# A change to a kernel

A Trainium2 kernel in raw Bass. Each change is traced through the code before it is run; then its result is given, and at the end why.

## The inputs

From the reference program:

~~~python
D_MODEL = 1024
BATCH = 1
SEQ = 256
DEPTH = 2
HEAD_DIM = 64
HGRN_WIDTH = D_MODEL // 4
HGRN_HEADS = HGRN_WIDTH // HEAD_DIM
HGRN_KEY_DIM = HEAD_DIM
HGRN_VAL_DIM = HEAD_DIM
HGRN_KEY_WIDTH = HGRN_HEADS * HGRN_KEY_DIM
HGRN_CHUNK = 64
ATTN_WIDTH = 3 * D_MODEL // 8
ATTN_HEADS = ATTN_WIDTH // HEAD_DIM
DILATED_PAIRS = ((128, 1), (512, 4), (2048, 16))
ATTN_BLOCK = 128
NUM_BUCKETS = 32
MAX_DISTANCE = 2048
SSM_WIDTH = D_MODEL - HGRN_WIDTH - ATTN_WIDTH
SSM_HEADS = SSM_WIDTH // HEAD_DIM
SSM_GROUPS = 2
SSM_STATE = 128
SSM_CONV = 4
SSM_CHUNK = 64
SSM_CONV_CH = SSM_WIDTH + 2 * SSM_GROUPS * SSM_STATE
MIX_WIDTH = HGRN_WIDTH + ATTN_WIDTH + SSM_WIDTH
IN_SIZES = (HGRN_KEY_WIDTH, HGRN_KEY_WIDTH, HGRN_WIDTH, HGRN_WIDTH, ATTN_WIDTH, ATTN_WIDTH, ATTN_WIDTH, SSM_WIDTH, SSM_CONV_CH, SSM_HEADS)
IN_COLS = 2 * HGRN_KEY_WIDTH + 2 * HGRN_WIDTH + 3 * ATTN_WIDTH + SSM_WIDTH + SSM_CONV_CH + SSM_HEADS
PEER_HEADS = 8
PEER_NKEYS = 128
PEER_DKEY = 128
def setup_inputs(seed=0):
    out = dict(first_inputs(seed))
    for name, value in second_inputs(seed + 1).items():
        if name != "x":
            out[name + "_2"] = value
    return out
def setup_inputs(seed=0):
    import zlib
    import numpy as np
    out = dict(_drawn_inputs(seed))
    spreads = {}
    factors = {'hgrn_norm_w': 5.056,
     'q_norm_w': 8.0,
     'k_norm_w': 8.0,
     'rel_bias': 2.783,
     'ssm_d': 4.402,
     'ffn_norm_w': 8.0,
     'ret_gn_2': 8.0,
     'sg_ln_2': 8.0,
     'norm_xa_2': 8.0,
     'norm_mem_2': 8.0,
     'norm_ffn_2': 3.745,
     'final_norm_2': 2.852}
    for name, (base, spread) in spreads.items():
        noise = np.random.default_rng([zlib.crc32(name.encode()), seed]).standard_normal(out[name].shape)
        drawn = base * np.exp(spread * noise) if base else spread * noise
        out[name] = jnp.asarray(drawn.astype(out[name].dtype))
    for name, factor in factors.items():
        out[name] = (out[name] * factor).astype(out[name].dtype)
    return out
~~~

## The kernel

This version passes the check below. Parts that the changes do not touch are left out, as marked.

~~~python
from collections import defaultdict
from contextlib import ExitStack, contextmanager
import numpy as np
import concourse.bass as bass
from concourse import mybir
ALU = mybir.AluOpType
ACT = mybir.ActivationFunctionType
AX = mybir.AxisListType
F32 = mybir.dt.float32
F32R = mybir.dt.float32r
U32 = mybir.dt.uint32
P = 128
T = 256
D = 1024
TT = T // P
KD = D // P
DEPTH = 2
# ... lines 18 to 27 left out
BUCKETS, MAX_DISTANCE = 32, 2048
REL = T + P - 1
NKEYS, TOPK, PEER_HEADS = 128, 16, 8
HC = PEER_HEADS * 2
CHUNK = 64
SPANS = [32, 16, 8, 4, 2, 1]
MASKED = [16, 8, 4, 2, 1]
# ... lines 35 to 40 stand in the diff
D_FF = 2816
KF = D_FF // P
HYBRID_BLOCKS = [
# ... lines 44 to 77 left out
N_HYBRID_CONST = 2 * (T + P) + REL + len(MASKED) * P
N_SECOND_CONST = 4 * (T + P) + 2 * TT * 32 + P
N_PHASE_CONST = max(N_HYBRID_CONST, N_SECOND_CONST)
class Steps:
    def __init__(self, before=None):
        self.known = before
        self.marks, self.per, self.turns, self.semaphores = {}, {}, {}, {}
# ... lines 85 to 101 stand in the diff
            self.path.append((name, i, base))
            self.counts = defaultdict(int)
            yield i
        for counted, n in self.counts.items():
            self.steps.per[name, counted] = n
            base[counted] += turns * n
        self.path.pop()
        self.counts = base
    def value(self, counted, loops, value, back=0):
        known = self.steps.known
        semaphore = self.steps.semaphores[counted]
        if known is None:
            return semaphore, 1
        mine = {name: i for name, i, _ in self.path}
        shared = [loop for loop, _ in loops if loop in mine]
        moving = []
        for loop, base in loops:
            per = known.per[loop, counted]
            value += base
            if loop in mine:
                moving.append((mine[loop], per))
            else:
                value += (known.turns[loop] - 1) * per
            if back and loop == shared[-1]:
                value -= back * per
        assert value > 0, (counted, loops, value)
        unit = 16 if counted.startswith("dma") else 1
        total = value * unit
        for i, per in moving:
            total = i * (per * unit) + total
        return semaphore, total
# ... lines 133 to 139 stand in the diff
def constants():
    p = np.arange(P)[:, None]
    common = np.zeros((P, N_COMMON), np.float32)
# ... lines 143 to 150 left out
    hybrid = np.zeros((P, N_HYBRID_CONST), np.float32)
# ... lines 152 to 164 left out
        at = 2 * (T + P) + REL + n * P
        hybrid[:, at:at + P] = (p // (2 * span) == t // (2 * span)) & (p // span % 2 == 0) & (t // span % 2 == 1)
    second = np.zeros((P, N_SECOND_CONST), np.float32)
    gamma = 1.0 - np.exp2(-5.0 - np.arange(RET_HEADS))
    for h in range(RET_HEADS):
        at = h * (T + P)
# ... lines 171 to 173 left out
    at = 4 * (T + P)
# ... lines 175 to 180 left out
def build(nc, dram, out, steps):
    ctx = ExitStack()
    with ctx:
        def sb(name, shape, dt=F32):
            return ctx.enter_context(nc.sbuf_tensor(name, shape, dt))
        for name in ("vector", "scalar", "tensor", "pool", "dma_w0", "dma_w1", "dma_down0", "dma_down1", "dma_up0",
                     "dma_up1", "dma_start", "dma_const", "dma_params", "dma_bias_out", "dma_bias_in", "dma_out"):
            steps.semaphores[name] = ctx.enter_context(nc.semaphore(name))
        X = sb("x_res", [P, TT, D])
        with nc.sbuf_tensor("h_t", [P, KD, T], F32) as HT:
            pass
# ... lines 192 to 202 stand in the diff
            HELD_HI, HELD_LO = (first.enter_context(nc.sbuf_tensor(n, [P, 2, T], F32R)) for n in ("held_hi", "held_lo"))
        GELU = sb("gelu", [P, 2, 512])
        COEF_HI, COEF_LO = sb("coef_hi", [P, 2, 512], F32R), sb("coef_lo", [P, 2, 512], F32R)
        KEYS = sb("keys", [P, P])
        with nc.sbuf_tensor("arena", [P, 32768], F32) as ARENA:
            pass
        with ExitStack() as feed:
            feed.enter_context(nc.sbuf_tensor("arena_front", [P, TT * D + N_SPAR + TT * D], F32))
            W_HI, W_LO = (feed.enter_context(nc.sbuf_tensor(n, [P, 2, 4096], F32R)) for n in ("w_hi", "w_lo"))
            FF_HI, FF_LO = (feed.enter_context(nc.sbuf_tensor(n, [P, KF, T], F32R)) for n in ("ff_hi", "ff_lo"))
        with nc.sbuf_tensor("mix_lo", [P, KD, T], F32R) as MIX_LO:
            pass
        with ExitStack() as mixing:
            mixing.enter_context(nc.sbuf_tensor("arena_before", [P, 32768 - 4 * QUARTER], F32))
            Q_HI, Q_LO = (mixing.enter_context(nc.sbuf_tensor(n, [P, 2, QUARTER], F32R)) for n in ("q_hi", "q_lo"))
# ... lines 218 to 224 stand in the diff
        IDENT, FLIP = COMMON[:, 0:P], COMMON[:, P:2 * P]
        IOTA, IOTA16 = COMMON[:, 2 * P:3 * P], COMMON[:, 3 * P:3 * P + 16]
        bias_rows = nc.dram_tensor("bias_rows", [AT_HEADS, REL], F32, kind="Internal").ap()
# ... lines 228 to 272 left out
        BESTI = BESTI.bitcast(U32)
        KI = split(KI.bitcast(U32), "p (c n) -> p c n", c=2)
# ... lines 275 to 282 stand in the diff
            KD * T)
        WSM, VN, YC, YCT = (ONE[:, n * 512:(n + 1) * 512] for n in range(4))
# ... lines 285 to 307 left out
        block = ctx.enter_context(nc.Block())
        def weight_block(sp, blocks, tag, l, j):
            name, k0, k, c0, w = blocks[j]
            if j >= 2:
                through = ("mm" if blocks is not SECOND_BLOCKS else "lo" if j - 2 >= FEED else
                           "lo3" if j - 2 in MIXED else "mm")
                sp.e.wait_ge(*sp.at(f"{tag}{j - 2}_{through}"))
            for half in range(2):
                if name == "w1w3":
                    src, kk, first = ("w1_2", "w3_2")[half], KD, 0
                    view = ring(j, 2 * KD, w)[:, half * KD:(half + 1) * KD, :]
                else:
                    src, kk = name, k // 2
                    first = half * kk
# ... lines 322 to 326 left out
                sp.e.dma_start(view, ap).then_inc(*sp.count(f"{tag}{j}_in" if half else None, f"dma_w{j % 2}"))
        def peer_block(sp, which, b, slot, l, name=None):
            n = 2 * D
            if which == "down":
                ap = bass.AP(tensor=dram["peer_down"].tensor, offset=l * (NKEYS * NKEYS * D) + b * (2 * P * D),
                             ap=[[D, P], [P * D, 2], [1, D]])
                view = RING[:, slot, 0:n].rearrange("p (j n) -> p j n", j=2)
            else:
                ap = bass.AP(tensor=dram["peer_up"].tensor, offset=l * (NKEYS * NKEYS * D) + b * (2 * D),
# ... lines 336 to 341 stand in the diff
            return f"outa_mm{b}" if u == 3 else f"outa_quarter{b}{u}"
        def block_size(j):
# ... lines 344 to 387 left out
        def product(pe, tag, blocks, j, kind, src, bank, free=(), first=True, last=True):
# ... lines 389 to 392 left out
            W = ring(j, k, w)
# ... lines 394 to 407 left out
            m.then_inc(*pe.count(f"{tag}{j}_mm"))
# ... lines 409 to 412 left out
        def product_piece(pe, blocks, j, kind, n):
            _, _, k, _, w = blocks[j]
            W, bank = ring(j, k, w), 2 * (j % 2)
            for kc in range(k):
# ... lines 417 to 420 left out
                else:
                    cw = min(P, w - n * P)
                    m = pe.e.matmul(PS[0:cw, bank + n // 2, (n % 2) * T:(n % 2 + 1) * T], W[:, kc, n * P:n * P + cw],
# ... lines 424 to 430 stand in the diff
                p.e.dma_start(HPAR[:, :], bass.AP(tensor=dram["hybrid_par"].tensor, offset=l * (P * N_HYBRID),
                                                  ap=[[N_HYBRID, P], [1, N_HYBRID]])) \
# ... lines 433 to 444 left out
        def hybrid_scalar(a, l):
# ... lines 446 to 537 left out
            for j in (10, 11):
                a.e.wait_ge(*a.at(f"h{j}_mm"))
                for b in range(2):
                    h = 4 * (j - 10) + 2 * b
                    a.e.activation(PQ[:, h:h + 2, :].rearrange("p h t -> p (h t)"), PS[:, 2 * (j % 2) + b, :],
                                   ACT.Copy).then_inc(*a.count(f"h{j}_ev" if b else None))
# ... lines 544 to 549 left out
            with a.loop("lead", BLOCKS // 8) as i:
                for b in range(2):
                    a.e.wait_ge(*a.at(f"lead_mm{b}"))
                    a.e.activation(ARENA[:, bass.ds(i * 1024 + (GATES + 512 * b), 512)], PS[:, 4 + b, :],
# ... lines 554 to 570 stand in the diff
            with a.loop("outa", BLOCKS // 8) as i:
                for b in range(2):
                    for u in range(4):
                        j, half = divmod(u, 2)
                        if half == 0:
                            a.e.wait_ge(*a.at(f"fold{b}"))
                            a.e.wait_ge(*a.at(quarter_done(1 - b, 2 * j + 1), back=1 - b))
                            a.e.activation(HELD_HI[:, j, :], ARENA[:, bass.ds(i * 1024 + (GATES + 512 * b + j * T), T)],
                                           ACT.Copy).then_inc(*a.count(f"held_hi{b}{j}"))
                        if u == 0:
                            a.e.wait_ge(*a.at(f"outa_in{b}", back=1))
                        a.e.wait_ge(*a.at(quarter_done(1 - b, u), back=1 - b))
                        a.e.activation(ROW_HI[:, u, :], raw("up", b)[:, u * 512:(u + 1) * 512], ACT.Copy) \
# ... lines 584 to 605 stand in the diff
                gelu(0, "gelu0")
                a.e.wait_ge(*a.at("down0"))
                high("down", 0, "down_hi0")
                a.e.wait_ge(*a.at("coef0"))
                a.e.wait_ge(*a.at("out0", back=1))
                coef_high(0, "coef_hi0")
                a.e.wait_ge(*a.at("up1", back=1))
                a.e.wait_ge(*a.at("out1", back=1))
                high("up", 1, "up_hi1")
                a.e.wait_ge(*a.at("act_in1"))
                a.e.wait_ge(*a.at("coef_lo1", back=1))
# ... lines 617 to 620 left out
                a.e.wait_ge(*a.at("out1", back=1))
# ... lines 622 to 643 left out
        def hybrid_tensor(pe, l):
# ... lines 645 to 653 left out
            def piece(j, n):
                i, last = block_pieces(HYBRID_BLOCKS[j])[n]
# ... lines 656 to 800 left out
            for t in range(TT):
                for h in range(PEER_HEADS):
                    for c in range(2):
                        r = 64 * c
# ... lines 805 to 854 stand in the diff
                m = pe.e.matmul(PS[:, b, :], KEYS[:, :], PHASE[:, 0:512], start=True, stop=False,
                                skip_group_check=True)
            with pe.loop("outa", BLOCKS // 8) as i:
                for b in range(2):
                    for u in range(4):
                        j, half = divmod(u, 2)
                        pe.e.wait_ge(*pe.at(f"held_lo{b}{j}"))
                        pe.e.wait_ge(*pe.at(f"row_lo{b}{u}"))
                        for n in range(4):
                            k, o = 4 * half + n, slice(n * P, (n + 1) * P)
                            hi, lo = ROW_HI[:, u, o], ROW_LO[:, half, o]
                            for w, x in ((hi, HELD_HI), (hi, HELD_LO), (lo, HELD_HI)):
# ... lines 867 to 878 stand in the diff
                        o = slice(j * D + kc * P, j * D + (kc + 1) * P)
                        passes = ((DOWN_HI, HT_HI), (DOWN_HI, HT_LO), (DOWN_LO, HT_HI))
                        for n, (w, x) in enumerate(passes):
# ... lines 882 to 897 left out
            with pe.loop("peer", BLOCKS // 4 - 1):
                pe.e.wait_ge(*pe.at("up_lo_first"))
                pe.e.wait_ge(*pe.at("down_lo1", back=1))
# ... lines 901 to 919 left out
            out_of_parts(1, last=True).then_inc(*pe.count("out_last1"))
# ... lines 921 to 928 left out
        def hybrid_vector(v, l):
            def bc(ap, n):
                return ap.unsqueeze(2).broadcast_to([P, ap.shape[1], n])
            def rstd(tag, n, width, src, dst):
                v.e.wait_ge(*v.mine())
                v.e.tensor_scalar(STAT[:, src:src + n], STAT[:, src:src + n], 1.0 / width, EPS, ALU.mult,
                                  ALU.add).then_inc(*v.count(f"{tag}_ms"))
# ... lines 936 to 938 left out
            v.e.wait_ge(*v.mine())
            v.e.memset(XB[:, :, 0:3], 0.0).then_inc(*v.count("hybrid_start"))
# ... lines 941 to 947 stand in the diff
            v.e.wait_ge(*v.at("h0_ev"))
            for c in range(2):
                v.e.tensor_scalar(FS[:, c, :], FS[:, c, :], STAT[:, 2 + c:3 + c], STAT[:, c:c + 1], ALU.mult,
                                  ALU.add).then_inc(*v.count())
            v.e.wait_ge(*v.mine())
            v.e.tensor_scalar(LOGF, FS.rearrange("p c t -> p (c t)"), TINY, None, ALU.max).then_inc(*v.count("forget"))
            v.e.tensor_scalar(KEY, FS, -1.0, 1.0, ALU.mult, ALU.add).then_inc(*v.count())
# ... lines 955 to 972 left out
            v.e.tensor_tensor(W64.rearrange("p c n s -> p (c n) s"), chunks[0],
                              chunks[0][:, :, CHUNK - 1:CHUNK].broadcast_to([P, 8, CHUNK]), ALU.subtract) \
# ... lines 975 to 980 stand in the diff
                                  PS[:, 4 + b, :].rearrange("p (h s) -> p h s", h=2),
                                  PHASE[:, 0:T].unsqueeze(1).broadcast_to([P, 2, T]), ALU.add).then_inc(*v.count())
# ... lines 983 to 1009 left out
            for n, span in enumerate(MASKED + [0]):
                at = 2 * (T + P) + REL + n * P
                mask = PHASE[:, at:at + P] if span else IDENT
                bank = 4 + 2 * (n % 2)
# ... lines 1014 to 1156 left out
                top_keys(v, t)
            choice_gates(v)
            v.e.wait_ge(*v.at("key_mm1"))
# ... lines 1160 to 1182 stand in the diff
                        j, half = divmod(u, 2)
                        if half == 0:
                            n = 2 * b + j
# ... lines 1186 to 1197 left out
                        else:
                            v.e.wait_ge(*v.at(quarter_done(1 - b, u + 2), back=1 - b))
                        v.e.tensor_tensor(ROW_LO[:, half, :], raw("up", b)[:, u * 512:(u + 1) * 512],
                                          ROW_HI[:, u, :].bitcast(F32), ALU.subtract) \
                            .then_inc(*v.count(f"row_lo{b}{u}"))
            def low(which, slot, name):
                hi, lo = (DOWN_HI, DOWN_LO) if which == "down" else (UP_HI, UP_LO)
                v.e.tensor_tensor(lo[:, slot, :], raw(which, slot), hi[:, slot, :].bitcast(F32), ALU.subtract) \
                    .then_inc(*v.count(name))
# ... lines 1207 to 1215 stand in the diff
            low("up", 0, "up_lo_first")
            def coef(b, n2, name):
                act = GELU[:, b, :].rearrange("p (j t) -> p j t", j=2)
# ... lines 1219 to 1255 left out
        def top_keys(v, t):
# ... lines 1257 to 1298 left out
            for c in range(2):
                v.e.wait_ge(*v.mine())
                v.e.tensor_tensor(E3, bc16(KF_[:, c, :]), IOTA16.unsqueeze(1).broadcast_to([P, P, TOPK]),
                                  ALU.is_equal).then_inc(*v.count())
# ... lines 1303 to 1306 left out
                v.e.tensor_reduce(HKR[:, t, c, :], E3, AX.X, ALU.add).then_inc(*v.count())
        def choice_gates(v):
# ... lines 1309 to 1315 left out
            for t in range(TT):
                v.e.tensor_tensor(HKR[:, t, 2, :].rearrange("p (h k) -> p h k", h=PEER_HEADS),
                                  BESTV[:, t, :].rearrange("p (h k) -> p h k", h=PEER_HEADS),
                                  STAT[:, 16 + 8 * t:24 + 8 * t].unsqueeze(2).broadcast_to([P, PEER_HEADS, TOPK]),
# ... lines 1320 to 1338 stand in the diff
                p.e.dma_start(SPAR[:, 0:N_SECOND],
                              bass.AP(tensor=dram["second_par"].tensor, offset=l * (P * N_SECOND),
# ... lines 1341 to 1345 left out
        def second_scalar(a, l):
            norm_scalar(a, "nm", MEMX, ["second_start", "mem_in"])
            for j in (0, 1):
                a.e.wait_ge(*a.at(f"s{j}_mm"))
                for b in range(2):
                    k = 4 * j + 2 * b
                    a.e.activation(MK[:, k:k + 2, :].rearrange("p k t -> p (k t)"),
                                   PS[:, 2 * (j % 2) + b, :], ACT.Copy).then_inc(*a.count(f"s{j}_ev" if b else None))
            for j in (2, 3):
                a.e.wait_ge(*a.at(f"s{j}_mm"))
# ... lines 1356 to 1555 left out
        def second_vector(v, l):
# ... lines 1557 to 1726 left out
            for t in range(TT):
                for half in range(2):
                    x = X[:, t, half * 512:(half + 1) * 512]
                    v.e.tensor_tensor(x, PS[:, 4 + 2 * t + half, :], x, ALU.add) \
                        .then_inc(*v.count("second_end" if t and half else None))
        @block.sync
        def _(eng):
            sp = Program(eng, "sync", steps)
# ... lines 1735 to 1758 stand in the diff
                        peer_block(sp, "down", i * 2 + (BLOCKS // 2 + 2 + b), b, l, f"down{b}")
                    sp.e.wait_ge(*sp.at("up_lo0", back=1))
                    peer_block(sp, "up", i * 2 + (BLOCKS // 2 + 2), 0, l, "up0")
                    sp.e.wait_ge(*sp.at("up_lo1"))
                    peer_block(sp, "up", i * 2 + (BLOCKS // 2 + 3), 1, l, "up1")
            sp.e.wait_ge(*sp.at("hybrid_end"))
            eng.dma_start(PHASE[:, 0:N_SECOND_CONST], dram["second_const"]) \
                .then_inc(*sp.count("second_const_in", "dma_const"))
            second_loads(sp)
            sp.e.wait_ge(*sp.at("result"))
            eng.dma_start(out.rearrange("b (t p) d -> p (b t) d", p=P), SCR) \
                .then_inc(*sp.count("out_done", "dma_out"))
            sp.e.wait_ge(*sp.at("out_done"))
        @block.gpsimd
        def _(eng):
            p = Program(eng, "pool", steps)
            p.e.wait_ge(*p.at("start_in"))
            p.e.tensor_tensor(LB[:, 15:16], COMMON[:, 0:1], COMMON[:, 0:1], ALU.add).then_inc(*p.count())
            p.e.wait_ge(*p.at("bias_sb"))
            eng.dma_start(bias_rows, SCR[0:AT_HEADS, 0, 0:REL]).then_inc(*p.count("bias_out", "dma_bias_out"))
# ... lines 1779 to 1781 left out
        def _(eng):
            a = Program(eng, "scalar", steps)
            a.e.wait_ge(*a.at("lower_off"))
            eng.activation(LB[:, 6:10], LB[:, 6:10], ACT.Exp).then_inc(*a.count("lower_exp"))
            a.e.wait_ge(*a.at("bias_mm"))
# ... lines 1787 to 1796 stand in the diff
        def _(eng):
# ... lines 1798 to 1809 stand in the diff
            v = Program(eng, "vector", steps)
            v.e.wait_ge(*v.at("start_in"))
            raw = LB[:, 0:4].rearrange("p (l c) -> p l c", l=DEPTH)
            off = LB[:, 6:10].rearrange("p (l c) -> p l c", l=DEPTH)
            eng.tensor_tensor(LB[:, 4:6], LB[:, 0:2], LB[:, 2:4], ALU.max).then_inc(*v.count())
# ... lines 1815 to 1818 left out
            eng.tensor_tensor(LB[:, 4:6], LB[:, 6:8], LB[:, 8:10], ALU.add).then_inc(*v.count())
            v.e.wait_ge(*v.mine())
            eng.reciprocal(LB[:, 4:6], LB[:, 4:6]).then_inc(*v.count())
# ... lines 1822 to 1825 left out
            eng.tensor_tensor(LB[:, 10:12], LB[:, 6:8], LB[:, 6:8], ALU.subtract).then_inc(*v.count())
            eng.tensor_tensor(LB[:, 12:14], LB[:, 6:8], LB[:, 8:10], ALU.add).then_inc(*v.count())
# ... lines 1828 to 1838 stand in the diff
            v.e.wait_ge(*v.at("final_in"))
            eng.tensor_tensor(SCR, SCR, FINAL.unsqueeze(1).broadcast_to([P, TT, D]), ALU.mult) \
# ... lines 1841 to 1875 left out
def kernel(**inputs):
# ... lines 1877 to 1879 left out
    def program(steps):
        nc = bacc.Bacc("TRN2", target_bir_lowering=False, num_devices=1)
        dram = {k: nc.dram_tensor(f"in_{k}", v.shape, F32, kind="ExternalInput").ap() for k, v in arrays.items()}
# ... lines 1883 to 1885 left out
    counts = Steps()
# ... lines 1887 to 1890 left out
~~~

## The check

Each version is built for the chip and then run in the instruction-level simulator with its race detector on. The run must end, and the outputs must be finite and agree with the reference within bounds. A version can fail by a data race, a semaphore race, a deadlock, NaN or inf, wrong values, a read of memory that it has not written, or a refusal by the build. The simulator fills memory that was never written with NaN and refuses most reads of bytes that still belong to an earlier tile.

## Change 1, to the kernel above

~~~diff
--- before.py
+++ after.py
@@ -35,6 +35,8 @@
 TINY = 1e-36
 BLOCKS = NKEYS // 2
 GROUP = 8
+GROUPS_OF_TOKENS = T // GROUP
+GATE_BANKS = {"gate": (6, 2), "outb": (6, 4)}
 GATES = T * NKEYS // 2
 IN2 = 3 * 256 + 2 * 256 + 2 * 512 + 512 + 3 * D
 RET_HEADS, RET_V = 4, 128
@@ -85,17 +87,26 @@
 class Program:
     def __init__(self, engine, own_name, steps):
         self.e, self.own_name, self.steps = engine, own_name, steps
-        self.path, self.counts = [], defaultdict(int)
+        self.path, self.counts, self.layer = [], defaultdict(int), None
     def count(self, name=None, stream=None):
         counted = stream or self.own_name
         self.counts[counted] += 1
         if name:
+            name = self.named(name)
             assert name not in self.steps.marks, name
             self.steps.marks[name] = (counted, [(loop, base[counted]) for loop, _, base in self.path],
                                       self.counts[counted])
         return self.steps.semaphores[counted], 16 if stream else 1
+    def named(self, name):
+        return f"{name}@{self.layer}" if self.layer else name
+    def layers(self, name, n):
+        for l in range(n):
+            self.layer = f"{name}{l}"
+            yield l
+        self.layer = None
     @contextmanager
     def loop(self, name, turns):
+        name = self.named(name)
         base = self.counts
         self.steps.turns[name] = turns
         with self.e.Fori(0, turns) as i:
@@ -133,7 +144,11 @@
     def at(self, name, back=0):
         if self.steps.known is None:
             return self.steps.semaphores["dma_start"], 1
-        return self.value(*self.steps.known.marks[name], back)
+        marks = self.steps.known.marks
+        if self.named(name) in marks:
+            return self.value(*marks[self.named(name)], back)
+        last = [f"{name}@{stage}{DEPTH - 1}" for stage in ("hybrid", "second")]
+        return self.value(*marks[next(k for k in (name, *last) if k in marks)], back)
     def mine(self, lag=0):
         loops = [(loop, base[self.own_name]) for loop, _, base in self.path]
         return self.value(self.own_name, loops, self.counts[self.own_name] - lag)
@@ -192,11 +207,16 @@
         HT_LO = sb("h_t_lo", [P, KD, T], F32R)
         RING = sb("ring", [P, 2, 4096])
         COMMON = sb("common_sb", [P, N_COMMON])
-        PHASE = sb("phase_sb", [P, N_PHASE_CONST])
+        with nc.sbuf_tensor("hot_second", [P, 2, GROUP, 2, 64], F32R) as HOT2:
+            pass
+        PHASE = sb("phase_sb", [P, max(N_PHASE_CONST, 4 * GROUP * 64)])
         HPAR = sb("hybrid_params", [P, N_HYBRID])
         LB = sb("lower", [P, 16])
         STAT = sb("stat", [P, 128])
         with nc.sbuf_tensor("one_hot", [P, 3072], F32) as ONE:
+            pass
+        with nc.sbuf_tensor("hot_first", [P, 2, GROUP, P], F32R) as HOT1, \
+                nc.sbuf_tensor("hot_mask", [P, GROUP, 64], F32) as MASK:
             pass
         with ExitStack() as first:
             ROW_HI = first.enter_context(nc.sbuf_tensor("row_hi", [P, 4, 512], F32R))
@@ -218,7 +238,8 @@
         sb("arena_gates", [P, GATES])
         DOWN_HI, DOWN_LO = sb("down_hi", [P, 2, 2 * D], F32R), sb("down_lo", [P, 2, 2 * D], F32R)
         UP_HI, UP_LO = sb("up_hi", [P, 2, 2 * D], F32R), sb("up_lo", [P, 2, 2 * D], F32R)
-        with nc.sbuf_tensor("hk_t", [P, 3, T], F32) as HK, nc.sbuf_tensor("row_lo", [P, 2, 512], F32R) as ROW_LO:
+        with nc.sbuf_tensor("hk_t", [P, 2, T], F32) as HK, nc.sbuf_tensor("gate_parts", [P, T, 2], F32R) as PARTS, \
+                nc.sbuf_tensor("row_lo", [P, 2, 512], F32R) as ROW_LO:
             pass
         HT_HI = sb("h_t_hi", [P, KD, T], F32R)
         PS = ctx.enter_context(nc.psum_tensor("ps", [P, 8, 512], F32))
@@ -275,8 +296,6 @@
         KF_ = split(KF_, "p (c n) -> p c n", c=2)
         HKR = ONE[:, 0:TT * 3 * P].rearrange("p (t c n) -> p t c n", t=TT, c=3)
         G = split(ARENA[:, 0:GATES], "p (t n) -> p t n", t=T)
-        HOT1 = ONE[:, 0:2048].rearrange("p (b j n) -> p b j n", b=2, j=GROUP)
-        HOT2 = ONE[:, 2048:3072].rearrange("p (b j n) -> p b j n", b=2, j=GROUP)
         (SPAR, MEMX, MK, MV, ABC, Z3, YA, QKVG, ZG, GT, MER, QKR, QKT2, DM, R, RT, MT), _ = carve(
             after_scr, N_SPAR, TT * D, KD * T, TT * D, 4 * T, 2 * (T + 2), 2 * T, TT * 1536,
             TT * 512, TT * 3 * D, TT * D, TT * 512, 4 * T, 4 * (T + P), TT * 512, 4 * T,
@@ -336,6 +355,11 @@
                              ap=[[NKEYS * D, P], [1, n]])
                 view = RING[:, slot, n:2 * n]
             sp.e.dma_start(view, ap).then_inc(*sp.count(name, f"dma_{which}{slot}"))
+        def gate_group(n):
+            return ARENA[:, n * GROUP * 64:(n + 1) * GROUP * 64].rearrange("p (j n) -> p j n", j=GROUP)
+        def gate_sums(name, n):
+            bank = GATE_BANKS[name][n % 2]
+            return PS[:, bank:bank + 2, :].rearrange("p b (j i n) -> p (b j) i n", i=2, n=64)
         def raw(which, slot):
             return RING[:, slot, 0:2 * D] if which == "down" else RING[:, slot, 2 * D:4 * D]
         def quarter_done(b, u):
@@ -424,7 +448,7 @@
                                     HT[:, kc, :], start=kc == 0, stop=kc == k - 1)
             return m
         def hybrid_pool(p):
-            with p.loop("hybrid", DEPTH) as l:
+            for l in p.layers("hybrid", DEPTH):
                 p.e.wait_ge(*p.at("hybrid_start"))
                 p.e.wait_ge(*p.mine())
                 p.e.tensor_tensor(LB[:, 15:16], COMMON[:, 0:1], COMMON[:, 0:1], ALU.add).then_inc(*p.count())
@@ -554,17 +578,17 @@
                                    ACT.Gelu_apprx_tanh).then_inc(*a.count(f"lead_act{b}"))
             a.e.wait_ge(*a.at("best_off"))
             a.e.activation(BESTV, OFF, ACT.Exp).then_inc(*a.count("best_exp"))
-            def gates_out(name, i, k):
-                a.e.wait_ge(*a.at(f"{name}_gate{k}"))
-                a.e.activation(ARENA[:, bass.ds(i * (4 * 512) + k * 512, 512)], PS[:, 6 + k % 2, :], ACT.Copy) \
-                    .then_inc(*a.count(f"{name}_gate_out{k}"))
-            with a.loop("gate", BLOCKS // 8) as i:
-                for b in range(2):
-                    a.e.wait_ge(*a.at(f"gate_mm{b}"))
-                    a.e.activation(ARENA[:, bass.ds(i * 1024 + (GATES + 512 * (16 + b)), 512)], PS[:, 4 + b, :],
-                                   ACT.Gelu_apprx_tanh).then_inc(*a.count(f"gate_act{b}"))
-                    gates_out("gate", i, 2 * b)
-                    gates_out("gate", i, 2 * b + 1)
+            def gates_out(name, n):
+                a.e.wait_ge(*a.at(f"{name}_gate{n}"))
+                a.e.activation(gate_group(n), gate_sums(name, n)[:, :, 0, :], ACT.Copy) \
+                    .then_inc(*a.count(f"{name}_high{n}"))
+            for i in range(BLOCKS // 4):
+                gates_out("gate", 2 * i)
+                a.e.wait_ge(*a.at(f"gate_mm{i}"))
+                at = GATES + 512 * (16 + i)
+                a.e.activation(ARENA[:, at:at + 512], PS[:, 4 + i % 2, :], ACT.Gelu_apprx_tanh) \
+                    .then_inc(*a.count(f"gate_act{i}"))
+                gates_out("gate", 2 * i + 1)
             def high(which, slot, name):
                 to = DOWN_HI if which == "down" else UP_HI
                 a.e.activation(to[:, slot, :], raw(which, slot), ACT.Copy).then_inc(*a.count(name))
@@ -584,22 +608,21 @@
                             .then_inc(*a.count(f"row_hi{b}{u}"))
             a.e.wait_ge(*a.at("outa_mm1"))
             for b in range(2):
-                a.e.wait_ge(*a.at(f"gate_in{b}"))
+                a.e.wait_ge(*a.at(f"gate_in{BLOCKS // 4 - 2 + b}"))
                 high("down", b, f"down_hi_first{b}")
-            with a.loop("outb", BLOCKS // 8) as i:
-                for k in range(4):
-                    gates_out("outb", i, k)
-            a.e.wait_ge(*a.at("outb_hot3"))
+            for n in range(GROUPS_OF_TOKENS):
+                gates_out("outb", n)
+            a.e.wait_ge(*a.at(f"outb_hot{GROUPS_OF_TOKENS - 1}"))
             a.e.activation(HT_HI[:, :, :], HT[:, :, :], ACT.Copy).then_inc(*a.count("ht_hi"))
-            a.e.wait_ge(*a.at("outb_in0"))
-            a.e.wait_ge(*a.at("outb_mm1"))
+            a.e.wait_ge(*a.at(f"outb_in{BLOCKS // 4 - 2}"))
+            a.e.wait_ge(*a.at(f"outb_mm{BLOCKS // 4 - 1}"))
             high("up", 0, "up_hi_first")
             def gelu(b, name):
                 a.e.activation(GELU[:, b, :], PS[:, 4 + b, :], ACT.Gelu_apprx_tanh).then_inc(*a.count(name))
             def coef_high(b, name):
                 a.e.activation(COEF_HI[:, b, :], GELU[:, b, :], ACT.Copy).then_inc(*a.count(name))
             a.e.wait_ge(*a.at("act_in_first"))
-            a.e.wait_ge(*a.at("outb_gate3"))
+            a.e.wait_ge(*a.at(f"outb_gate{GROUPS_OF_TOKENS - 1}"))
             with a.loop("peer", BLOCKS // 4 - 1):
                 a.e.wait_ge(*a.at("act_in0", back=1))
                 a.e.wait_ge(*a.at("coef_lo0", back=1))
@@ -805,50 +828,48 @@
                         m = pe.e.matmul(PS[:, 4 * t + 2 * c + h // 4, (h % 4) * P:(h % 4 + 1) * P],
                                         PQ[r:r + 64, h, t * P:(t + 1) * P], KEYS[r:r + 64, :], start=True, stop=True)
                 m.then_inc(*pe.count(f"key_mm{t}"))
-            def act_in(b, bank):
-                for j in range(2):
-                    for kc in range(KD):
-                        m = pe.e.matmul(PS[:, bank, j * T:(j + 1) * T],
-                                        RING[:, b, j * D + kc * P:j * D + (kc + 1) * P], HT[:, kc, :],
-                                        start=kc == 0, stop=kc == KD - 1)
+            def act_half(b, bank, j):
+                for kc in range(KD):
+                    m = pe.e.matmul(PS[:, bank, j * T:(j + 1) * T],
+                                    RING[:, b, j * D + kc * P:j * D + (kc + 1) * P], HT[:, kc, :],
+                                    start=kc == 0, stop=kc == KD - 1)
                 return m
-            def out_of(b, coefficients, last=False):
-                for j in range(2):
-                    for k in range(KD):
-                        at = 2 * D + j * D + k * P
-                        m = pe.e.matmul(PS[:, k // 2, (k % 2) * T:(k % 2 + 1) * T], RING[:, b, at:at + P],
-                                        coefficients(j), start=False, stop=last and j == 1, skip_group_check=True)
+            def out_half(b, coefficients, j):
+                for k in range(KD):
+                    at = 2 * D + j * D + k * P
+                    m = pe.e.matmul(PS[:, k // 2, (k % 2) * T:(k % 2 + 1) * T], RING[:, b, at:at + P],
+                                    coefficients, start=False, stop=False, skip_group_check=True)
                 return m
-            def stored(i, block):
-                return lambda j: ARENA[:, bass.ds(i * 1024 + (GATES + 512 * block + j * T), T)]
-            def gates(name, k):
-                pe.e.wait_ge(*pe.at(f"{name}_hot{k}"))
-                if k < 2:
-                    pe.e.wait_ge(*pe.at(f"{name}_gate_out{k + 2}", back=1))
-                else:
-                    pe.e.wait_ge(*pe.at(f"{name}_gate_out{k - 2}"))
+            def gates(name, n):
+                pe.e.wait_ge(*pe.at(f"{name}_hot{n}"))
+                if n >= 2:
+                    pe.e.wait_ge(*pe.at(f"{name}_low{n - 2}"))
                 for j in range(GROUP):
-                    m = pe.e.matmul(PS[:, 6 + k % 2, j * 64:(j + 1) * 64], HOT1[:, k % 2, j, :], HOT2[:, k % 2, j, :],
-                                    start=True, stop=True)
-                m.then_inc(*pe.count(f"{name}_gate{k}"))
+                    at = j % 4 * P
+                    m = pe.e.matmul(PS[:, GATE_BANKS[name][n % 2] + j // 4, at:at + P], HOT1[:, n % 2, j, :],
+                                    HOT2[:, n % 2, j, :, :].rearrange("p i n -> p (i n)"), start=True, stop=True)
+                m.then_inc(*pe.count(f"{name}_gate{n}"))
             with pe.loop("lead", BLOCKS // 8):
                 pe.e.wait_ge(*pe.at("key_ev1"))
                 for b in range(2):
                     pe.e.wait_ge(*pe.at(f"lead_in{b}", back=1))
                     pe.e.wait_ge(*pe.at(f"lead_act{b}", back=1))
-                    act_in(b, 4 + b).then_inc(*pe.count(f"lead_mm{b}"))
+                    act_half(b, 4 + b, 0)
+                    act_half(b, 4 + b, 1).then_inc(*pe.count(f"lead_mm{b}"))
             pe.e.wait_ge(*pe.at("hkr"))
             for t in range(TT):
                 for c in range(3):
                     m = pe.e.transpose(PS[:, t, c * P:(c + 1) * P], HKR[:, t, c, :], IDENT)
                 m.then_inc(*pe.count(f"hk_t{t}"))
-            with pe.loop("gate", BLOCKS // 8):
-                for b in range(2):
-                    pe.e.wait_ge(*pe.at(f"gate_in{b}", back=1))
-                    pe.e.wait_ge(*pe.at(f"gate_act{b}", back=1))
-                    act_in(b, 4 + b).then_inc(*pe.count(f"gate_mm{b}"))
-                    gates("gate", 2 * b)
-                    gates("gate", 2 * b + 1)
+            for i in range(BLOCKS // 4):
+                b = i % 2
+                pe.e.wait_ge(*pe.at(f"gate_in{i - 2}" if i >= 2 else f"lead_in{b}"))
+                pe.e.wait_ge(*pe.at(f"gate_act{i - 2}" if i >= 2 else f"lead_act{b}"))
+                act_half(b, 4 + b, 0)
+                gates("gate", 2 * i)
+                act_half(b, 4 + b, 1).then_inc(*pe.count(f"gate_mm{i}"))
+                gates("gate", 2 * i + 1)
+            pe.e.wait_ge(*pe.at("phase_in"))
             pe.e.wait_ge(*pe.at("zero"))
             pe.e.wait_ge(*pe.at("hk_read"))
             for b in range(4):
@@ -867,12 +888,13 @@
                                 m = pe.e.matmul(PS[:, k // 2, (k % 2) * T:(k % 2 + 1) * T], w, x[:, j, :],
                                                 start=False, stop=False, skip_group_check=True)
                         m.then_inc(*pe.count(quarter_done(b, u)))
-            with pe.loop("outb", BLOCKS // 8) as i:
-                for b in range(2):
-                    pe.e.wait_ge(*pe.at(f"outb_in{b}", back=1))
-                    out_of(b, stored(i, 16 + b)).then_inc(*pe.count(f"outb_mm{b}"))
-                    gates("outb", 2 * b)
-                    gates("outb", 2 * b + 1)
+            for i in range(BLOCKS // 4):
+                b, at = i % 2, GATES + 512 * (16 + i)
+                pe.e.wait_ge(*pe.at(f"outb_in{i - 2}" if i >= 2 else f"outa_in{b}"))
+                out_half(b, ARENA[:, at:at + T], 0)
+                gates("outb", 2 * i)
+                out_half(b, ARENA[:, at + T:at + 2 * T], 1).then_inc(*pe.count(f"outb_mm{i}"))
+                gates("outb", 2 * i + 1)
             def act_in_parts(b):
                 for j in range(2):
                     for kc in range(KD):
@@ -941,7 +963,7 @@
             norm_vector(v, "n1", X)
             v.e.wait_ge(*v.at("params_in"))
             turn_vector(v, "n1", HT, KD, hpar("attn_norm"))
-            v.e.tensor_copy(STAT[:, 0:2], LB[:, bass.ds(l * 2 + 10, 2)]).then_inc(*v.count())
+            v.e.tensor_copy(STAT[:, 0:2], LB[:, l * 2 + 10:l * 2 + 12]).then_inc(*v.count())
             v.e.wait_ge(*v.mine())
             v.e.tensor_scalar(STAT[:, 2:4], STAT[:, 0:2], -1.0, 1.0, ALU.mult, ALU.add).then_inc(*v.count())
             v.e.wait_ge(*v.mine())
@@ -975,6 +997,7 @@
                 .then_inc(*v.count("fall64"))
             for span in SPANS[:-1]:
                 fall(span, DECAYED[span].rearrange("p (n s) -> p n s", s=2 * span))
+            v.e.wait_ge(*v.at("phase_in"))
             v.e.wait_ge(*v.at("flip"))
             for b in range(3):
                 v.e.tensor_tensor(BIAS1[:, 2 * b:2 * b + 2, :],
@@ -1160,23 +1183,31 @@
             v.e.memset(KEYS[:, :], 0.0).then_inc(*v.count("zero"))
             v.e.wait_ge(*v.mine())
             v.e.tensor_copy(LB[:, 14:15], COMMON[:, 0:1]).then_inc(*v.count())
-            def hot(name, i, k, half):
-                if k < 2:
-                    v.e.wait_ge(*v.at(f"{name}_gate{k + 2}", back=1))
-                else:
-                    v.e.wait_ge(*v.at(f"{name}_gate{k - 2}"))
-                for j in range(GROUP):
-                    at = i * (4 * GROUP) + (GROUP * k + j)
-                    v.e.tensor_scalar(HOT1[:, k % 2, j, :], IOTA, HK[:, 0, bass.ds(at, 1)], None, ALU.is_equal) \
-                        .then_inc(*v.count())
-                    v.e.tensor_scalar(HOT2[:, k % 2, j, :], IOTA[:, half * 64:(half + 1) * 64],
-                                      HK[:, 1, bass.ds(at, 1)], HK[:, 2, bass.ds(at, 1)], ALU.is_equal, ALU.mult) \
-                        .then_inc(*v.count(f"{name}_hot{k}" if j == GROUP - 1 else None))
-            with v.loop("gate", BLOCKS // 8) as i:
-                for k in range(4):
-                    hot("gate", i, k, 0)
-            v.e.wait_ge(*v.at("gate_gate_out3"))
-            v.e.tensor_copy(LB[:, 14:15], COMMON[:, 0:1]).then_inc(*v.count())
+            def hot(name, n, half):
+                at = n * GROUP
+                def each(ap, w):
+                    return ap.unsqueeze(2).broadcast_to([P, GROUP, w])
+                if n >= 2:
+                    v.e.wait_ge(*v.at(f"{name}_gate{n - 2}"))
+                v.e.tensor_tensor(HOT1[:, n % 2, :, :], IOTA.unsqueeze(1).broadcast_to([P, GROUP, P]),
+                                  each(HK[:, 0, at:at + GROUP], P), ALU.is_equal).then_inc(*v.count())
+                v.e.wait_ge(*v.mine(1))
+                v.e.tensor_tensor(MASK[:, :, :], IOTA[:, half * 64:(half + 1) * 64].unsqueeze(1).broadcast_to([P, GROUP, 64]),
+                                  each(HK[:, 1, at:at + GROUP], 64), ALU.is_equal).then_inc(*v.count())
+                v.e.wait_ge(*v.mine())
+                v.e.tensor_tensor(HOT2[:, n % 2, :, :, :], MASK[:, :, :].unsqueeze(2).broadcast_to([P, GROUP, 2, 64]),
+                                  PARTS[:, at:at + GROUP, :].bitcast(F32).unsqueeze(3).broadcast_to([P, GROUP, 2, 64]),
+                                  ALU.mult).then_inc(*v.count(f"{name}_hot{n}"))
+            def gates_low(name, n):
+                v.e.wait_ge(*v.at(f"{name}_high{n}"))
+                v.e.tensor_tensor(gate_group(n), gate_sums(name, n)[:, :, 1, :], gate_group(n), ALU.add) \
+                    .then_inc(*v.count(f"{name}_low{n}"))
+            for n in range(GROUPS_OF_TOKENS + 2):
+                if n < GROUPS_OF_TOKENS:
+                    hot("gate", n, 0)
+                if n >= 2:
+                    gates_low("gate", n - 2)
+            v.e.wait_ge(*v.mine())
             with v.loop("outa", BLOCKS // 8) as i:
                 for b in range(2):
                     for u in range(4):
@@ -1207,9 +1238,11 @@
             for b in range(2):
                 v.e.wait_ge(*v.at(f"down_hi_first{b}"))
                 low("down", b, f"down_lo_first{b}")
-            with v.loop("outb", BLOCKS // 8) as i:
-                for k in range(4):
-                    hot("outb", i, k, 1)
+            for n in range(GROUPS_OF_TOKENS + 2):
+                if n < GROUPS_OF_TOKENS:
+                    hot("outb", n, 1)
+                if n >= 2:
+                    gates_low("outb", n - 2)
             v.e.wait_ge(*v.at("ht_hi"))
             v.e.tensor_tensor(HT_LO[:, :, :], HT[:, :, :], HT_HI[:, :, :].bitcast(F32), ALU.subtract).then_inc(*v.count("ht_lo"))
             v.e.wait_ge(*v.at("up_hi_first"))
@@ -1320,19 +1353,23 @@
                                   ALU.mult).then_inc(*v.count("hkr" if t else None))
             for t in range(TT):
                 v.e.wait_ge(*v.at(f"hk_t{t}"))
-                v.e.tensor_copy(HK[:, :, t * P:(t + 1) * P], PS[:, t, 0:3 * P].rearrange("p (c n) -> p c n", c=3)) \
+                o = slice(t * P, (t + 1) * P)
+                v.e.tensor_copy(PARTS[:, o, 0], PS[:, t, 2 * P:3 * P]).then_inc(*v.count())
+                v.e.tensor_copy(HK[:, :, o], PS[:, t, 0:2 * P].rearrange("p (c n) -> p c n", c=2)).then_inc(*v.count())
+                v.e.wait_ge(*v.mine(1))
+                v.e.tensor_tensor(PARTS[:, o, 1], PS[:, t, 2 * P:3 * P], PARTS[:, o, 0].bitcast(F32), ALU.subtract) \
                     .then_inc(*v.count("hk_read" if t else None))
         def bc16(ap):
             return ap.unsqueeze(2).broadcast_to([P, ap.shape[1], TOPK])
         def second_loads(sp):
             sp.e.dma_start(MEMX, dram["mem_2"].rearrange("b (t p) d -> p (b t) d", p=P)) \
                 .then_inc(*sp.count("mem_in", "dma_start"))
-            with sp.loop("second", DEPTH) as l:
+            for l in sp.layers("second", DEPTH):
                 sp.e.wait_ge(*sp.at("second_start"))
                 for j in range(len(SECOND_BLOCKS)):
                     weight_block(sp, SECOND_BLOCKS, "s", l, j)
         def second_pool(p):
-            with p.loop("second", DEPTH) as l:
+            for l in p.layers("second", DEPTH):
                 p.e.wait_ge(*p.at("second_start"))
                 p.e.wait_ge(*p.mine())
                 p.e.tensor_tensor(LB[:, 15:16], COMMON[:, 0:1], COMMON[:, 0:1], ALU.add).then_inc(*p.count())
@@ -1735,24 +1772,31 @@
             eng.dma_start(X[:, :, :], dram["x"].rearrange("b (t p) d -> p (b t) d", p=P)) \
                 .then_inc(*sp.count(None, "dma_start"))
             eng.dma_start(COMMON[:, :], dram["common"]).then_inc(*sp.count(None, "dma_start"))
-            eng.dma_start(PHASE[:, 0:N_HYBRID_CONST], dram["hybrid_const"]).then_inc(*sp.count(None, "dma_start"))
+            eng.dma_start(PHASE[0:BUCKETS, 0:REL], dram["hybrid_const"][0:BUCKETS, 2 * (T + P):2 * (T + P) + REL]) \
+                .then_inc(*sp.count(None, "dma_start"))
             eng.dma_start(STAT[0:BUCKETS, 0:AT_HEADS], dram["rel_bias"]).then_inc(*sp.count(None, "dma_start"))
             eng.dma_start(LB[:, 0:4], dram["lower_bounds"]).then_inc(*sp.count("start_in", "dma_start"))
-            with sp.loop("hybrid", DEPTH) as l:
+            for l in sp.layers("hybrid", DEPTH):
                 sp.e.wait_ge(*sp.at("hybrid_start"))
                 for j in range(len(HYBRID_BLOCKS)):
                     weight_block(sp, HYBRID_BLOCKS, "h", l, j)
+                    if j == 0:
+                        sp.e.wait_ge(*sp.at("bias_mm"))
+                        sp.e.dma_start(PHASE[:, 0:N_HYBRID_CONST], dram["hybrid_const"]) \
+                            .then_inc(*sp.count("phase_in", "dma_const"))
                 n = len(HYBRID_BLOCKS)
                 for b in range(2):
                     sp.e.wait_ge(*sp.at(f"h{n - 2 + b}_mm"))
                     peer_block(sp, "down", b, b, l)
                     peer_block(sp, "up", b, b, l)
-                for which, loops in (("down", ("lead", "gate")), ("up", ("outa", "outb"))):
-                    for k, name in enumerate(loops):
-                        with sp.loop(name, BLOCKS // 8) as i:
-                            for b in range(2):
-                                sp.e.wait_ge(*sp.at(f"row_lo{b}3" if name == "outa" else f"{name}_mm{b}"))
-                                peer_block(sp, which, i * 2 + (16 * k + 2 + b), b, l, f"{name}_in{b}")
+                for which, first, second in (("down", "lead", "gate"), ("up", "outa", "outb")):
+                    with sp.loop(first, BLOCKS // 8) as i:
+                        for b in range(2):
+                            sp.e.wait_ge(*sp.at(f"row_lo{b}3" if first == "outa" else f"lead_mm{b}"))
+                            peer_block(sp, which, i * 2 + (2 + b), b, l, f"{first}_in{b}")
+                    for i in range(BLOCKS // 4):
+                        sp.e.wait_ge(*sp.at(f"{second}_mm{i}"))
+                        peer_block(sp, which, 18 + i, i % 2, l, f"{second}_in{i}")
                 with sp.loop("peer", BLOCKS // 4 - 1) as i:
                     for b in range(2):
                         sp.e.wait_ge(*sp.at(f"down_lo{b}", back=1))
@@ -1787,10 +1831,10 @@
             eng.activation(SCR[0:AT_HEADS, 0, 0:REL], PS[0:AT_HEADS, 6, 0:REL], ACT.Copy) \
                 .then_inc(*a.count("bias_sb"))
             a.e.wait_ge(*a.at("bias_out"))
-            with a.loop("hybrid", DEPTH) as l:
+            for l in a.layers("hybrid", DEPTH):
                 hybrid_scalar(a, l)
             a.e.wait_ge(*a.at("hybrid_end"))
-            with a.loop("second", DEPTH) as l:
+            for l in a.layers("second", DEPTH):
                 second_scalar(a, l)
             norm_scalar(a, "end", X, ["second_end"])
         @block.tensor
@@ -1798,12 +1842,12 @@
             pe = Program(eng, "tensor", steps)
             pe.e.wait_ge(*pe.at("start_in"))
             eng.matmul(PS[0:AT_HEADS, 6, 0:REL], STAT[0:BUCKETS, 0:AT_HEADS],
-                       PHASE[0:BUCKETS, 2 * (T + P):2 * (T + P) + REL], start=True, stop=True) \
+                       PHASE[0:BUCKETS, 0:REL], start=True, stop=True) \
                 .then_inc(*pe.count("bias_mm"))
-            with pe.loop("hybrid", DEPTH) as l:
+            for l in pe.layers("hybrid", DEPTH):
                 hybrid_tensor(pe, l)
             pe.e.wait_ge(*pe.at("second_const_in"))
-            with pe.loop("second", DEPTH) as l:
+            for l in pe.layers("second", DEPTH):
                 second_tensor(pe, l)
         @block.vector
         def _(eng):
@@ -1828,11 +1872,11 @@
             v.e.wait_ge(*v.mine())
             eng.tensor_tensor(LB[:, 12:14], LB[:, 12:14], LB[:, 6:8], ALU.subtract).then_inc(*v.count())
             v.e.wait_ge(*v.at("bias_mm"))
-            with v.loop("hybrid", DEPTH) as l:
+            for l in v.layers("hybrid", DEPTH):
                 hybrid_vector(v, l)
             v.e.wait_ge(*v.at("second_const_in"))
             v.e.wait_ge(*v.at("mem_in"))
-            with v.loop("second", DEPTH) as l:
+            for l in v.layers("second", DEPTH):
                 second_vector(v, l)
             norm_vector(v, "end", X)
             v.e.wait_ge(*v.mine())
~~~

### Trace

1. The hunks in order.
   - Constants: `GROUPS_OF_TOKENS` = 32. `GATE_BANKS` gives "gate" banks 6 and 2, "outb" banks 6 and 4.
   - `Program`: marks carry a layer suffix, and `layers` unrolls DEPTH. `at` falls back to the last layer.
   - SBUF: HOT2 aliases PHASE, HOT1 and MASK alias ONE, and PARTS joins HK and ROW_LO under HT_HI.
   - Views: `gate_group` and `gate_sums` (two banks each) are added. The old HOT views go.
   - Scalar: `gates_out` copies the high half, and the gate and outb loops unroll.
   - Tensor: `act_half`, `out_half`, `gates` with N=128, a `phase_in` wait, unrolled loops.
   - Vector: batched `hot`, new `gates_low`, static LB slice, `phase_in` wait.
   - `choice_gates`: PARTS split into high and low.
   - Sync: a small first PHASE load, a full one per layer on `dma_const`, unrolled peer loads.
   - Block bodies: `layers` replaces the DEPTH loop, and the bias matmul reads PHASE[0:32, 0:REL].

2. Marks. `gate_in3` in layer 0 becomes `gate_in3@hybrid0`, and a loop becomes `lead@hybrid0` on every engine alike. `hybrid_end` asked for outside a layer resolves to `@hybrid1`. Inside "second", `mem_in` has no suffix and is found as a bare name. For `lead_in0` with back=1 at trip 0 of layer 0, the base is 1 (the preload on `dma_down0`), so the value is 1+1-1 = 1, which is the preload. Names resolve.

3. Spaces. HOT2 is 2·8·2·64 = 2048 floats, and PHASE is at least 4·8·64 = 2048. HOT1 2048 plus MASK 512 is 2560, within ONE's 3072. HK 512 + PARTS 512 + ROW_LO 1024 = 2048, exactly HT_HI's 8·256. All fit, and the writers of the aliases are checked next.

4. Does the PHASE reload in layer 1 hit HOT2 reads? Sync first waits for `hybrid_start@hybrid1`, a vector mark after layer 0's vector work, which included `gates_low("outb", 31)`. That waited on `outb_high31`, which scalar issues after `outb_gate31`. The PE reads of HOT2 are therefore over. In layer 0 the full load waits on `bias_mm`, so the small region is no longer being read. The vector engine waits on `phase_in` before its PHASE additions.

5. `hot` on VectorE, n=0: HOT1 reads HK. The `mine()` after the KEYS memset covers HK and both PARTS columns. The Trainium skill says VectorE's drain does not protect a same-engine read after write, so waits matter. MASK is written after `mine(1)`, which at n=1 covers HOT2(0), the reader of MASK. HOT2 reads MASK after `mine()`. At n=16, `gate_gate14` frees slot 0. At n=31, `gate_gate29` frees slot 1. HOT1 over HKR: the transposes ended before `hk_read` through `hk_t0` and `hk_t1`. Ordered.

6. `hot("outb", 0)` and `hot("outb", 1)` have no gate wait. Are the old readers of ROW_HI, HELD_HI and HOT2 finished? Vector has waited on `down_hi_first1`, which scalar issues after `outa_mm1`, the last mark of the outa loop. That also places them after the zeroing matmuls reading PHASE[:, 0:512]. Those matmuls read HOT2 slot 0, finite values against zero KEYS, complete at `gate_hot30`. This closes.

7. `choice_gates`: PARTS column 0 is copied, then HK, then `mine(1)` covers the column-0 copy before the subtraction reads it. The subtraction has one PSUM input, and column 1 is a separate address. For F32R output, the rounded high part is read back bitcast, so high plus low restores the gate. Legal and ordered.

8. Gate pipeline banks. Group 0 uses 6 and 7, group 1 uses 2 and 3, group 16 uses 6 and 7, group 31 uses 2 and 3. The matmul at j=7 writes bank 3, columns 384:512. PE waits on `{name}_low{n-2}` from n=2 on; `low{n-2}` follows `high{n-2}`, because `gates_low` waits on it. Group 31 thus waits on `gate_low29`. Inside the phase, bank reuse is ordered, and act_half uses banks 4 and 5 under `gate_act{i-2}`. Groups 0 and 1 meet only banks that scalar has finished reading (`key_ev0`, `key_ev1`), ordered by PE's wait on `key_ev1` in the lead loop.

9. What follows the last group on PE? After `gates("gate", 31)` the lines are `pe.e.wait_ge(*pe.at("phase_in"))`, `pe.e.wait_ge(*pe.at("zero"))`, `pe.e.wait_ge(*pe.at("hk_read"))`, then `for b in range(4):` and `m = pe.e.matmul(PS[:, b, :], KEYS[:, :], PHASE[:, 0:512], start=True, ...)`. The numbering puts the for at 854 and the matmul at 855, so no line stands between. At b=2 and b=3 this overwrites banks 2 and 3, where group 31 lies.

10. Do any of the three waits cover the readers of group 31? `phase_in` is the DMA from the start of the layer. `zero` is the KEYS memset, counted before `hot("gate", 0)`. `hk_read` is counted earlier, in `choice_gates`. The readers are scalar's `gates_out("gate", 31)`, which starts on `gate_gate31`, and vector's `gates_low("gate", 31)`, which starts on `gate_high31`. Both come after the newest thing PE has waited for, `gate_low29`. The `gate_act` waits at i=15 name `gate_act13`, older still. Nothing orders the zeroing of banks 2 and 3 after these reads. The former code kept gates in banks 6 and 7, which the zeroing did not touch.

11. How close in time is it? PE goes from the increment of `gate_gate31` through already met waits to matmuls on banks 0 and 1, 512 columns each, then 2 and 3. Scalar's read starts on that same increment, and vector's read follows scalar's, so vector's may fall at or after the writes to banks 2 and 3. The Trainium skill's PSUM page says two engines on one bank and quadrant at once raise a collision, with no arbitration. An overwritten sum would also give a wrong gate.

12. The end of outb: group 31 sits in banks 4 and 5. The peer loop's first activations also use 4 and 5, but the lines before them are left out. Vector counts `ht_lo` after `gates_low("outb", 31)`, so a wait on it would order them. This stays undecided and adds nothing.

13. Weighing: names, aliases and same-engine waits hold. The missing order between PE's zeroing of banks 2 and 3 and the reads of gate group 31 is present on every schedule in both layers. The race detector should meet it in layer 0, before any output can be compared. The forecast is a data race on PSUM.

Verdict before the run: it fails with a data race (chance of passing: 5 in 100).

### Result

The version read memory that it had not written, or went out of bounds.

~~~text
RuntimeError: Attempt to read data for sbuf tensor phase_sb (id: 12) accessed memory that's potentially conflicting with
  - hot_second (line 210, 
~~~

## Trying a fix

The message names a read of `phase_sb` whose bytes may belong to `hot_second`, line 210; it is cut after that, so the reading instruction is unnamed. `HOT2` holds 2·8·2·64 = 2048 floats at the start of `PHASE`. `hot("gate", n)` writes them for 32 groups, and then the zeroing matmul reads `PHASE[:, 0:512]`, all inside slot 0. Step 6 took those bytes for harmless finite values; the check refuses the read through the old tensor. The `hot_second` declaration set it off. A repair needs 512 finite columns from a live tensor: two chunks of `HT`, which `act_half` has just read, serve. Moving `HOT2` would need space. The zeroing also overruns `gate` group 31 in banks 2 and 3, as steps 9 and 10 found; it has to wait for `gate_low31`.

~~~diff
--- before.py
+++ after.py
@@ -871,8 +871,9 @@
                 gates("gate", 2 * i + 1)
             pe.e.wait_ge(*pe.at("phase_in"))
+            pe.e.wait_ge(*pe.at(f"gate_low{GROUPS_OF_TOKENS - 1}"))
             pe.e.wait_ge(*pe.at("zero"))
             pe.e.wait_ge(*pe.at("hk_read"))
             for b in range(4):
-                m = pe.e.matmul(PS[:, b, :], KEYS[:, :], PHASE[:, 0:512], start=True, stop=False,
+                m = pe.e.matmul(PS[:, b, :], KEYS[:, :], HT[:, 0:2, :].rearrange("p k t -> p (k t)"), start=True, stop=False,
                                 skip_group_check=True)
             with pe.loop("outa", BLOCKS // 8) as i:
~~~

`HT` is finite and is rewritten only after `ht_hi`, which follows the zeroing through `outb_hot31`. Zero `KEYS` still give zero sums over 512 columns. `gate_low31` needs only `gate_high31` and `gate_gate31`, both reachable before the zeroing, so no cycle arises, and it orders both readers of banks 2 and 3. The remaining risk is a left-out reader of `PHASE` in layer 1, or a left-out peer wait around banks 4 and 5. Passing is more likely than not. Chance of passing: 77 in 100.

The patched version passed the check.

The run confirms that the refused read is gone and that the kernel with both edits passes; the patched version was not run on a chip. The patch cures both faults, though neither edit was run alone. The new wait also holds back the zeroing of banks 0 and 1, which group 31 does not use, so that overlap is given up. With `HT` as operand, the zeroing itself no longer needs `phase_in`. The forecast left the left-out `PHASE` readers and peer waits open. That `HT` stays unchanged from the zeroing until `ht_hi` also rests in part on lines left out, and the pass agrees with it.

## Why change 1 failed

The deciding rule is the check's own: most reads, this matmul's among them, are refused while their bytes still belong to another tensor, whatever the values are. In the kernel before the change the old `HOT2` was a slice of `ONE`, so `PHASE` kept its constants until the zeroing read them. On a chip this read would likely do no harm (not run): `KEYS` is zero, slot 0 holds finite masked gate parts, and the next `HOT2` write follows `outa_mm1`. The `HT` edit therefore changes no sum and only satisfies the ownership check, while the `gate_low31` edit adds an order that the chip needs.

The bank fault is separate. A PSUM bank may be overwritten only after its last readers, and `gate_low31` is the mark that follows both.

The trace in hindsight. Step 6 went wrong. It met the exact access and closed it: "Those matmuls read HOT2 slot 0, finite values against zero KEYS". That settles the arithmetic and the order, but assumes that the checker accepts `PHASE` as a name for bytes last written as `hot_second`. The alias line, `PHASE[:, 0:512]` and the check's stated rule showed otherwise. Step 4 tested only the reload and the vector reads of `PHASE`.

Steps 9 to 11 found a second fault that stands in the code. The patched version does not have it, since PE waits on `gate_low31` there. No run shows how the check would have reported it alone. Step 13 is false where it says that aliases hold. It ranked the bank fault first without noting that the b=0 matmul touches bank 0 and already reads `PHASE`, before any zeroing of banks 2 and 3.

To carry over. When a change lays a new tensor over an old one, list every read under the old name that follows a write under the new one. Most of these need a fresh write under the old name before them, or have to read a live tensor instead, unless the new tensor is moved or made a slice of the old one. With a finite other operand a zero multiplier makes the product harmless but does not make the read acceptable to an ownership check.
